# A change to a kernel

A Trainium2 kernel in Tile. Each change is traced through the code before it is run; then its result is given, and at the end why.

## The inputs

From the reference program:

~~~python
D_MODEL = 1024
BATCH = 1
SEQ = 512
DEPTH = 2
CHUNK = 64
D_CONV = D_MODEL // 4
CONV_WIDTH = 31
SB_HEAD_DIM = 64
D_SB = D_MODEL // 2
N_SB_HEADS = D_SB // SB_HEAD_DIM
RET_HEAD_DIM = 64
D_RET = D_MODEL // 4
N_RET_HEADS = D_RET // RET_HEAD_DIM
D_MIX = D_CONV + D_SB + D_RET
D_IN_PROJ = 2 * D_CONV + 3 * D_SB + 4 * D_RET
D_FF = ((8 * D_MODEL // 3 + 127) // 128) * 128
Q_BLOCK = 128
ROPE_BASE = 10000.0
EPS = 1e-6
DEPTH_2 = 1
MLA_WIDTH = D_MODEL // 2
MLA_V_DIM = 64
MLA_HEADS = MLA_WIDTH // MLA_V_DIM
MLA_QK_NOPE = 64
MLA_QK_ROPE = 32
MLA_Q_RANK = D_MODEL // 4
MLA_KV_RANK = D_MODEL // 8
ROPE_THETA = 10000.0
GDN_WIDTH = D_MODEL // 4
GDN_HEAD_DIM = 64
GDN_HEADS = GDN_WIDTH // GDN_HEAD_DIM
GDN_CONV = 4
POOL_WIDTH = D_MODEL - MLA_WIDTH - GDN_WIDTH
POOL_WINDOWS = (2, 4, 8, 16)
POOL_GROUPS = 4
POOL_GROUP_DIM = POOL_WIDTH // POOL_GROUPS
MIX_WIDTH = MLA_WIDTH + GDN_WIDTH + POOL_WIDTH
IN_PROJ_DIM = sum(IN_SIZES)
N_GROUPS = 4
EXPERTS_PER_GROUP = 8
def setup_inputs(seed=0):
    out = dict(first_inputs(seed))
    for name, value in second_inputs(seed + 1).items():
        if name != "x":
            out[name + "_2"] = value
    return out
def setup_inputs(seed=0):
    import zlib
    import numpy as np
    out = dict(_drawn_inputs(seed))
    spreads = {}
    factors = {'ffn1_norm': 2.707,
     'conv_ln_g': 4.112,
     'conv_ln_b': 4.161,
     'ret_norm_g': 4.755,
     'ffn2_norm': 3.888,
     'mla_q_norm_2': 8.0,
     'mla_kv_norm_2': 6.815,
     'gdn_out_norm_2': 17.42,
     'pool_scale_2': 9.701,
     'router_b_group_2': 26.716,
     'router_b_expert_2': 6.724}
    for name, (base, spread) in spreads.items():
        noise = np.random.default_rng([zlib.crc32(name.encode()), seed]).standard_normal(out[name].shape)
        drawn = base * np.exp(spread * noise) if base else spread * noise
        out[name] = __import__('jax').numpy.asarray(drawn.astype(out[name].dtype))
    for name, factor in factors.items():
        out[name] = (out[name] * factor).astype(out[name].dtype)
    return out
~~~

## The kernel

This version passes the check below. Parts that the changes do not touch are left out, as marked.

~~~python
import math
from contextlib import ExitStack
import numpy as np
import concourse.bass as bass
import concourse.tile as tile
from concourse import mybir
F32 = mybir.dt.float32
F32R = mybir.dt.float32r
I32 = mybir.dt.int32
BF16 = mybir.dt.bfloat16
AF = mybir.ActivationFunctionType
ALU = mybir.AluOpType
AX = mybir.AxisListType
PSUM = bass.MemoryType.PSUM
ALPHA = 2.0 ** 0.25
S, D, FF = 512, 1024, 2816
KT = D // 128
NJ = FF // 128
CHUNKS = [(0, 6), (6, 6), (12, 6), (18, 4)]
EPS, LN_EPS = 1e-6, 1e-5
NRAW, NRAW2 = 14, 1
W2RAW, T1BUFS, WBUFS = 2, 2, 5
ORDER = [(e + d, i) for e in range(33) for d, r in ((0, range(4)), (-1, range(4, 6))) if 0 <= e + d < 32 for i in r]
def pack_cols(w, cols):
    return np.ascontiguousarray(w[:, cols].reshape(-1, 128, len(cols)).transpose(1, 0, 2)).reshape(128, -1)
def prep(inp):
# ... lines 27 to 93 left out
    o["small2"] = np.ascontiguousarray(np.concatenate([
        gc, col(b["mla_q_norm"][0], 2), col(b["mla_kv_norm"][0], 1), col(b["pool_scale"][0], 2),
        col(np.tile(b["gdn_out_norm"][0], 2), 1), row(b["gdn_a_log"][0]), row(b["gdn_dt_bias"][0])], axis=1))
# ... lines 97 to 139 left out
    m, same = q, q // 64 == k // 64
# ... lines 141 to 153 left out
class Build:
    def __init__(self, ctx, tc, I, out, stop=None, start=None):
        self.start = start
        self.ctx, self.tc, self.nc, self.I, self.out, self.stop = ctx, tc, tc.nc, I, out, stop
        self.n, self.nload, self.raws = 0, 0, []
        ec = ctx.enter_context
        self.const = ec(tc.tile_pool(name="const", bufs=1))
        self.xp = ec(tc.tile_pool(name="xp", bufs=1))
    marks = []
    def mark(self, s):
        self.marks.append((self.n, s))
    def uid(self, s):
        self.n += 1
        return f"{s}_{self.n}"
    def wtile(self, src, width):
        nc = self.nc
        raw = self.wp.tile([128, 2048], F32, tag="raw", name=self.uid("raw"))
        hi = self.wp.tile([128, 2048], F32R, tag="whi", name=self.uid("whi"))
        lo = self.wp.tile([128, 2048], F32R, tag="wlo", name=self.uid("wlo"))
        nc.sync.dma_start(raw[:, :width], src)
        nc.scalar.activation(hi[:, :width], raw[:, :width], AF.Copy)
        nc.vector.tensor_tensor(lo[:, :width], raw[:, :width], hi[:, :width], op=ALU.subtract)
        return hi, lo
    def mm3(self, ps, wh, wl, xh, xl, start, stop):
        mm = self.nc.tensor.matmul
        mm(ps, wh, xh, start=start, stop=False)
        mm(ps, wh, xl, start=False, stop=False)
        mm(ps, wl, xh, start=False, stop=stop)
    def setup(self):
        nc, I = self.nc, self.I
        self.x = []
        for kt in range(KT):
            t = self.xp.tile([128, S], F32, tag="x", name=f"x{kt}", bufs=8)
            nc.sync.dma_start(t, I["xT"][:, kt * S:(kt + 1) * S])
            self.x.append(t)
        self.g = self.const.tile([128, 56], F32, name="norm_g")
        nc.sync.dma_start(self.g, I["norm_g"])
        self.ones = self.const.tile([128, 128], F32, name="ones")
        nc.vector.memset(self.ones, 1.0)
        c = self.const.tile([128, 256], F32, name="c128")
        nc.sync.dma_start(c, I["c128"][:, 0:256])
        self.ident, self.bones = c[:, 0:128], c[:, 128:256]
        self.sbmask_b, self.mmask_b, self.ident_b = (self.const.tile([128, 128], BF16, name=n) for n in ("sbmask", "mmask", "ident_b"))
        with self.tc.tile_pool(name="masks", bufs=1) as p:
# ... lines 198 to 201 left out
        self.mod = self.const.tile([128, 48], F32, name="mod")
        self.dram = self.ctx.enter_context(self.tc.tile_pool(name="dram", bufs=1, space=bass.MemoryType.DRAM))
        self.modd = self.dram.tile([48, 128], F32, name="modd")
        self.yd = self.dram.tile([48 * 64, D], F32, name="yd")
        self.bmod = self.const.tile([128, 48], F32, name="bmod")
        nc.sync.dma_start(self.bmod, I["b_mod"])
        self.eps = self.const.tile([128, 1], F32, name="eps")
        nc.vector.memset(self.eps, EPS)
    def setup2(self):
        nc, I = self.nc, self.I
        self.const2 = self.ctx.enter_context(self.tc.tile_pool(name="const2", bufs=1, reuse_waits="tile"))
        self.lneps = self.const2.tile([128, 1], F32, name="lneps")
        nc.vector.memset(self.lneps, LN_EPS)
        self.ones_b = self.const2.tile([128, 128], BF16, name="ones_b")
        nc.gpsimd.memset(self.ones_b, 1.0)
        self.tri_b = self.const2.tile([128, 128], BF16, name="tri_b")
        c = self.const2.tile([128, 255], F32, name="crt")
# ... lines 219 to 222 left out
        tile = lambda n, w, dt=F32: self.const2.tile([128, w], dt, name=n)
# ... lines 224 to 226 left out
    def rms_split(self, ni, fp):
# ... lines 228 to 230 left out
        for kt in range(KT):
            x, g = self.x[kt], self.g[:, ni * KT + kt:ni * KT + kt + 1]
            h = self.rp.tile([128, S], F32R, tag="xg", name=self.uid("xh"))
            lo = self.rp.tile([128, S], F32R, tag="xg", name=self.uid("xl"))
# ... lines 235 to 238 left out
            sq = fp.tile([128, S], F32, tag="t0", name=self.uid("sq"))
# ... lines 240 to 242 left out
            else:
                n = fp.tile([128, S], F32, tag="t1", name=self.uid("ssq"))
                nc.gpsimd.tensor_tensor(n, ssq, sq, op=ALU.add)
                ssq = n
        tot = self.ps.tile([128, S], F32, tag="o", name=self.uid("tot"), bufs=1)
        nc.tensor.matmul(tot, self.ones, ssq, start=True, stop=True)
        r = fp.tile([128, S], F32, tag="r", name=self.uid("r"), bufs=1)
        self.rsqrt(r, tot, 1.0 / D, self.eps, EPS, fp)
        return xh, xl, r
    def rsqrt(self, r, src, scale, eps_ap, eps, fp, tags=("t2", "t3"), tb=1):
        nc, shape = self.nc, list(r.shape)
        std = fp.tile(shape, F32, tag=tags[0], name=self.uid("std"), bufs=tb)
        nc.scalar.activation(std, src, AF.Sqrt, bias=eps_ap[:shape[0]], scale=scale)
        y = fp.tile(shape, F32, tag=tags[1], name=self.uid("y"), bufs=tb)
        nc.vector.tensor_scalar(y, src, scale, eps, op0=ALU.mult, op1=ALU.add)
        r0 = std
        nc.vector.reciprocal(r0, std)
        nc.vector.tensor_tensor(y, y, r0, op=ALU.mult)
        nc.vector.tensor_tensor(y, y, r0, op=ALU.mult)
        nc.vector.tensor_scalar(y, y, -0.5, 1.5, op0=ALU.mult, op1=ALU.add)
        nc.vector.tensor_tensor(r, r0, y, op=ALU.mult)
    def ffn(self, fi, ni):
        nc, tc, I = self.nc, self.tc, self.I
        with tc.tile_pool(name=self.uid("ffn"), bufs=2, reuse_waits="tile") as fp:
            xh, xl, r = self.rms_split(ni, fp)
            acts = {}
            def up(j):
                wh, wl = self.wtile(I["ffn_win"][fi, j], 2048)
                gp = self.ps.tile([128, S], F32, tag="mm", name=self.uid("gp"))
                up_ = self.ps.tile([128, S], F32, tag="mm", name=self.uid("up"))
# ... lines 273 to 276 left out
                gs = fp.tile([128, S], F32, tag="t0", name=self.uid("gs"))
                nc.vector.tensor_tensor(gs, gp, r, op=ALU.mult)
                s = fp.tile([128, S], F32, tag="t1", name=self.uid("s"))
                nc.scalar.activation(s, gs, AF.Silu)
                us = fp.tile([128, S], F32, tag="us", name=self.uid("us"))
                nc.vector.tensor_tensor(us, up_, r, op=ALU.mult)
                a = fp.tile([128, S], F32, tag="av", name=self.uid("a"))
                nc.vector.tensor_tensor(a, s, us, op=ALU.mult)
                acts[j] = self.split(a)
            def down(ci):
                j0, n = CHUNKS[ci]
                for mp in range(4):
                    src = I["ffn_wo6"][fi, ci * 4 + mp] if n == 6 else I["ffn_wo4"][fi, mp]
                    wh, wl = self.wtile(src, n * 256)
                    for q in range(2):
                        p = self.ps.tile([128, S], F32, tag="mm", name=self.uid("dp"))
                        for i in range(n):
                            c = slice(i * 256 + q * 128, i * 256 + q * 128 + 128)
                            ah, al = acts[j0 + i]
                            self.mm3(p, wh[:, c], wl[:, c], ah, al, i == 0, i == n - 1)
                        x = self.x[mp * 2 + q]
                        nc.vector.scalar_tensor_tensor(x, p, 0.5, x, op0=ALU.mult, op1=ALU.add)
# ... lines 299 to 307 left out
    def split(self, a):
        nc = self.nc
        h = self.rp.tile([128, S], F32R, tag="a", name=self.uid("ah"))
        lo = self.rp.tile([128, S], F32R, tag="a", name=self.uid("al"))
        nc.scalar.activation(h, a, AF.Copy)
        nc.vector.tensor_tensor(lo, a, h, op=ALU.subtract)
        return h, lo
    def load(self, pool, tag, shape, src, **kw):
        t = pool.tile(shape, F32, tag=tag, name=self.uid(tag), **kw)
        self.nc.sync.dma_start(t, src)
        return t
    def proj(self, src, xh, xl, order=range(KT)):
        wh, wl = self.wtile(src, 2048)
        out = [self.ps.tile([128, S], F32, tag="mm", name=self.uid("pj")) for _ in range(2)]
        for kt in range(KT):
            for q in range(2):
                c = slice(kt * 256 + q * 128, kt * 256 + q * 128 + 128)
                self.mm3(out[q], wh[:, c], wl[:, c], xh[kt], xl[kt], kt == 0, kt == KT - 1)
        return out
    def split_ps(self, p):
        nc = self.nc
        h = self.rp.tile([128, S], F32R, tag="a", name=self.uid("yh"))
        lo = self.rp.tile([128, S], F32R, tag="a", name=self.uid("yl"))
        nc.scalar.activation(h, p, AF.Copy)
        nc.vector.tensor_tensor(lo, p, h, op=ALU.subtract)
        return h, lo
    def mixer(self, l, ni):
        nc, tc, I, ps = self.nc, self.tc, self.I, self.ps
        mm, V, A, G = nc.tensor.matmul, nc.vector, nc.scalar, nc.gpsimd
        with tc.tile_pool(name=self.uid("mix"), bufs=2, reuse_waits="tile") as fp:
            def T(tag, shape=(128, S), dt=F32, **kw):
                return fp.tile(list(shape), dt, tag=tag, name=self.uid(tag), **kw)
# ... lines 340 to 342 left out
            rt = ps.tile([128, 4], F32, tag="o", name=self.uid("rt"), bufs=1)
# ... lines 344 to 348 left out
            def qk(i):
                pq, pk = self.proj(I["mix_win"][l, i], xh, xl)
                q, k = T("q"), T("k")
                V.scalar_tensor_tensor(q, pq, 0.125, r, op0=ALU.mult, op1=ALU.mult)
                V.tensor_tensor(k, pk, r, op=ALU.mult)
                return q, k
            def vproj():
                out = [ps.tile([128, S], F32, tag="mm", name=self.uid("pv")) for _ in range(4)]
# ... lines 357 to 369 left out
            def rvproj():
                wh, wl = self.wtile(I["mix_win"][l, 10], 2048)
                v = T("rv", (128, 4 * 256), bufs=1)
                for t in range(4):
                    ts = slice(t * 128, t * 128 + 128)
                    p = ps.tile([128, 256], F32, tag="mm", name=self.uid("prv"))
# ... lines 376 to 382 left out
            UNITS = [u for b in range(2) for u in ([(b, 3, 0)], [(b, 2, 0), (b, 0, 384)], [(b, 1, 0)])]
            def sb_weights(q, k):
                ws = {}
                for unit in UNITS:
                    z = ps.tile([128, S], F32, tag="z", name=self.uid("z"), bufs=2)
# ... lines 388 to 405 left out
            TUNITS = [[(0, 0, 0)], [(0, 1, 0), (0, 3, 384)], [(1, 0, 0)], [(1, 1, 0), (1, 3, 384)], [(0, 2, 0), (1, 2, 256)]]
            RUNITS = [u for b in range(2) for u in ([(b, 0, 0)], [(b, 1, 0), (b, 3, 384)], [(b, 2, 0)])]
            def sb_pair(i, q, k, v):
                ws = sb_weights(q, k)
                o = ps.tile([128, S], F32, tag="o", name=self.uid("sbo"), bufs=1)
                seen = {0: 0, 1: 0}
                for unit in TUNITS:
                    p = ps.tile([128, S], F32, tag="wt", name=self.uid("wtp"), bufs=1)
# ... lines 414 to 426 left out
            def conv(ci):
                pa, pb = self.proj(I["mix_win"][l, 6 + ci], xh, xl)
                bs, sg, vp = T("t0"), T("t1"), T("vp", (128, S + 30))
                V.tensor_tensor(bs, pb, r, op=ALU.mult)
                A.activation(sg, bs, AF.Sigmoid)
                V.tensor_tensor(sg, sg, r, op=ALU.mult)
                G.memset(vp[:, 0:30], 0.0)
                V.tensor_tensor(vp[:, 30:], pa, sg, op=ALU.mult)
                acc = T("acc")
                return vp, acc
            def taps(ci, vp, acc, k0, k1):
                for k in range(k0, k1):
                    w = cw[:, ci * 31 + k:ci * 31 + k + 1]
                    if k == 0:
                        V.tensor_scalar(acc, vp[:, 0:S], w, cb[:, ci:ci + 1], op0=ALU.mult, op1=ALU.add)
                    else:
                        V.scalar_tensor_tensor(acc, vp[:, k:k + S], w, acc, op0=ALU.mult, op1=ALU.add)
            def conv_norm(acc):
                mu = ps.tile([128, S], F32, tag="o", name=self.uid("mu"), bufs=1)
# ... lines 446 to 452 left out
                var = ps.tile([128, S], F32, tag="o", name=self.uid("var"), bufs=1)
# ... lines 454 to 464 left out
            def rot(p, cs, sn, tag):
                x, w = T("t0"), T("t1")
                V.tensor_tensor(x, p, r, op=ALU.mult)
                for b in range(4):
                    d, s = b * 32, (b ^ 1) * 32
                    V.tensor_copy(w[d:d + 32], x[s:s + 32])
                V.tensor_tensor(w, w, sn, op=ALU.mult)
                V.tensor_tensor(x, x, cs, op=ALU.mult)
                o = T(tag)
                V.tensor_tensor(o, x, w, op=ALU.add)
                return o
            def ret_qk(i, cs, sn):
                pq, pk = self.proj(I["mix_win"][l, 8 + i], xh, xl)
                return rot(pq, cs, sn, "q"), rot(pk, cs, sn, "k")
            def ret_pair(i, q, k, v):
                dec = [self.load(fp, "dec", [128, S], I["decay"][2 * i + b]) for b in range(2)]
                o = ps.tile([128, S], F32, tag="o", name=self.uid("ro"), bufs=1)
                seen = {0: 0, 1: 0}
                for unit in RUNITS:
                    z = ps.tile([128, S], F32, tag="z", name=self.uid("rz"), bufs=2)
# ... lines 485 to 494 left out
                mu = ps.tile([128, S], F32, tag="o", name=self.uid("rmu"), bufs=1)
# ... lines 496 to 499 left out
                var = ps.tile([128, S], F32, tag="o", name=self.uid("rvar"), bufs=1)
# ... lines 501 to 505 left out
            def gate():
                out = []
                for p in self.proj(I["mix_win"][l, 11], xh, xl):
                    g, sg = T("acc"), T("t0")
                    V.tensor_tensor(g, p, r, op=ALU.mult)
                    A.activation(sg, g, AF.Sigmoid)
                    V.tensor_tensor(g, g, sg, op=ALU.mult)
                    out.append(g)
                return out
# ... lines 515 to 543 left out
            for mp in range(4):
                wh, wl = self.wtile(I["mix_wout"][l, mp], 2048)
                for q in range(2):
                    p = ps.tile([128, S], F32, tag="mm", name=self.uid("op"))
# ... lines 548 to 552 left out
    def mod_step(self, fp, i):
        nc = self.nc
        if i < 8:
            if i == 0:
                self.zero = fp.tile([128, D], F32, tag="zero", name="zero", bufs=1)
                nc.gpsimd.memset(self.zero, 0.0)
            nc.sync.dma_start(self.yd[2048 + i * 128:2048 + i * 128 + 128, :], self.zero)
        if i % 24 == 0:
            c = fp.tile([128, D], F32, tag="wm", name=self.uid("craw"), bufs=2)
            nc.sync.dma_start(c, self.I["c"].broadcast_to([128, D]))
            self.cact = fp.tile([128, D], F32, tag="cact", name=self.uid("cact"), bufs=1)
# ... lines 564 to 567 left out
    def mod_end(self):
        V = self.nc.vector
        V.tensor_tensor(self.mod, self.mod, self.bmod, op=ALU.add)
        for sec in (1, 2, 4, 5):
            m = self.mod[:, sec * 8:sec * 8 + 8]
            V.tensor_scalar(m, m, 1.0, None, op0=ALU.add)
        p = self.ps.tile([48, 128], F32, tag="wt", name="modT", bufs=1)
        self.nc.tensor.transpose(p, self.mod, self.ident)
        row = self.rp.tile([128, S], F32, tag="a", name="modrow")
        V.tensor_copy(row[0:48, 0:128], p)
        self.nc.sync.dma_start(self.modd, row[0:48, 0:128])
    def wsplit(self, src, hi, lo):
        raw = self.w2.tile([128, S], F32, tag="raw", name=self.uid("raw2"), bufs=W2RAW)
        self.nc.sync.dma_start(raw, src)
        self.nc.scalar.activation(hi, raw, AF.Copy)
        self.nc.vector.tensor_tensor(lo, raw, hi.bitcast(F32), op=ALU.subtract)
    def wtile2(self, src, width=1024):
        hi, lo = (self.w2.tile([128, 1024], F32R, tag=t, name=self.uid(t + "2")) for t in ("whi", "wlo"))
        for c in range(0, width, S):
            self.wsplit(src[:, c:c + S], hi[:, c:c + S], lo[:, c:c + S])
        return hi, lo
    def ytile(self, dt=F32R):
        return self.yp.tile([128, S], dt, tag="y", name=self.uid("y2"), bufs=28)
    def split2(self, src, scale=None, to=None):
        nc = self.nc
        h, lo = to or (self.ytile(), self.ytile())
        if scale is None:
            nc.scalar.activation(h, src, AF.Copy)
            nc.vector.tensor_tensor(lo, src, h.bitcast(F32), op=ALU.subtract)
        else:
            nc.scalar.activation(h, src, AF.Copy, scale=scale)
            nc.vector.scalar_tensor_tensor(lo, src, scale, h.bitcast(F32), op0=ALU.mult, op1=ALU.subtract)
        return h, lo
    def second(self):
        nc, tc, I = self.nc, self.tc, self.I
        mm, V, A, G = nc.tensor.matmul, nc.vector, nc.scalar, nc.gpsimd
        ec = self.ctx.enter_context
        TP = lambda name, **kw: tc.tile_pool(name=name, bufs=2, reuse_waits="tile", **kw)
# ... lines 606 to 608 left out
        ps = self.st2.enter_context(tc.tile_pool(name="ps2", bufs=1, space=PSUM, reuse_waits="tile"))
        ds = ExitStack()
        dp = ds.enter_context(TP("gdn"))
        def P(tag, shape=(128, S)):
            return ps.tile(list(shape), F32, tag=tag, name=self.uid("p" + tag), bufs=2)
        def T(tag, shape=(128, S), dt=F32, pool=dp, **kw):
            return pool.tile(list(shape), dt, tag=tag, name=self.uid(tag), **kw)
# ... lines 616 to 628 left out
        y = [None] * 8
        def token_rsqrt(ssq, scale, pool=dp):
            p, r4 = P("z", (128, 4)), T("r4", (128, 4))
            for t in range(4):
                mm(p[:, t:t + 1], ssq[:, t * 128:t * 128 + 128], self.ones[:, 0:1], start=True, stop=True)
            self.rsqrt(r4, p, scale, self.eps, EPS, pool, tags=("s8a", "s8b"), tb=2)
            b = P("z")
            for t in range(4):
                mm(b[:, t * 128:t * 128 + 128], r4[:, t:t + 1].to_broadcast([128, 128]), self.ident, start=True, stop=True)
            return r4, b
# ... lines 639 to 648 left out
        _, rb = token_rsqrt(ssq, 1.0 / D)
# ... lines 650 to 666 left out
        def proj(i):
            wh, wl = self.wtile2(I["win2"][i])
            p = P("mm")
            for kt in range(KT):
                c = slice(kt * 128, kt * 128 + 128)
                self.mm3(p, wh[:, c], wl[:, c], hh[kt], hl[kt], kt == 0, kt == KT - 1)
            return p
# ... lines 674 to 677 left out
        def cols4(t, i):
            v = t.rearrange("p (t i b) -> p t i b", t=4, i=2)[:, :, i, :]
            return v[:, :, :, None].to_broadcast([128, 4, 2, 64])
# ... lines 681 to 737 left out
            def feat(src, tag):
                pt = P("g")
                for t in range(4):
                    nc.tensor.transpose(pt[:, t * 128:t * 128 + 128], src[:, t * 128:t * 128 + 128], self.ident)
                d = T(tag)
                A.activation(d, pt, AF.Copy)
                return d
# ... lines 745 to 825 left out
        GT = lambda tag, shape=(128, S), **kw: T(tag, shape, pool=gp, **kw)
        state = [None]
        Q, AL, U, W, oh = {}, {}, {}, {}, {}
        def gdn_scores(t):
# ... lines 830 to 835 left out
            QK, AT = GT("QK"), GT("Y")
# ... lines 837 to 855 left out
        def gdn_level(t, l):
# ... lines 857 to 860 left out
            Y = GT("Y")
# ... lines 862 to 875 left out
        def gdn_solve(t):
            QK, H = Q[t], t // 2
# ... lines 878 to 880 left out
            UW = GT("UW")
# ... lines 882 to 891 left out
            MB = []
            for c in range(2):
# ... lines 894 to 899 left out
                M, B = GT("M", (64, 256)), GT("B", (64, 256))
# ... lines 901 to 907 left out
            for c in range(2):
                M, B = MB[c]
# ... lines 910 to 920 left out
            for n, (b, i) in enumerate(bi):
                rows = slice(64 * b, 64 * b + 64)
                mm(po[rows, hs(i)], u(n), QK[:, hs(n)], start=i == 0, stop=False, skip_group_check=True)
                for c in range(2):
                    if old[c] is not None:
                        mm(po[rows, i * 128 + c * 64:i * 128 + c * 64 + 64], old[c][:, h6(n)],
                           qp[:, n * 128 + c * 64:n * 128 + c * 64 + 64], start=False, stop=False, skip_group_check=True)
            for i in range(2):
                if t % 2 == 0:
                    oh[H, i] = GT("o", (128, 256))
                A.activation(oh[H, i][:, t % 2 * 128:t % 2 * 128 + 128], po[:, hs(i)], AF.Copy)
        def gdn_out(H):
            p = P("g", (128, 8))
            for i in range(2):
                sq = T("t0")[:, 0:256]
                A.activation(sq, oh[H, i], AF.Square)
                for j in range(2):
                    c = (i * 2 + j) * 2
                    mm(p[:, c:c + 2], sq[:, j * 128:j * 128 + 128], self.bones[:, 0:128:64], start=True, stop=True)
            rs = T("r8", (128, 8))
            self.rsqrt(rs, p, 1.0, self.eps, EPS, dp, tags=("s8a", "s8b"), tb=2)
            p = P("g")
            for c in range(4):
                for b in range(2):
                    mm(p[64 * b:64 * b + 64, c * 128:c * 128 + 128], rs[:, c * 2 + b:c * 2 + b + 1].to_broadcast([128, 64]),
                       self.ident, start=True, stop=True)
            hs2 = slice(H * 256, H * 256 + 256)
# ... lines 948 to 959 left out
        def gdn(H):
            t0 = 2 * H
            self.mark('scores')
            gdn_scores(t0)
            gdn_scores(t0 + 1)
            self.mark('levels')
            for l in range(1, 6):
                gdn_level(t0, l)
                gdn_level(t0 + 1, l)
            self.mark('solve')
            gdn_solve(t0)
            gdn_solve(t0 + 1)
# ... lines 972 to 988 left out
        wk = [fp.tile([128, S], F32R, tag=t, name=self.uid(t), bufs=1) for t in ("wkh", "wkl")]
        self.wsplit(I["w_ukv"][0], *wk)
        vt = []
        for t in range(4):
            p = P("mm")
            ts = slice(t * 128, t * 128 + 128)
            mm(p, ckv[0][:, ts], wv[0][:, 0:S], start=True, stop=False)
            mm(p, ckv[1][:, ts], wv[0][:, 0:S], start=False, stop=False)
            mm(p, ckv[0][:, ts], wv[1][:, 0:S], start=False, stop=True)
            v = self.ytile(F32)
            A.activation(v, p, AF.Copy, scale=rkvt[:, t:t + 1])
            vt.append(v)
        wq = [None]
        QU = {0: [[(0, 0), (1, 128)]], 1: [[(2, 0)], [(3, 0)]]}
        KU = {0: [[(0, 0), (1, 256)]], 1: [[(0, 0), (1, 256)], [(2, 0), (3, 256)]]}
        def mla_pair(hp, H):
            ws = {}
            nk, hs2 = 256 * (H + 1), slice(H * 256, H * 256 + 256)
            for b in range(2):
# ... lines 1008 to 1020 left out
                for unit in QU[H]:
                    z = P("z")
                    w = T("w", pool=fp, bufs=WBUFS)
                    for qb, c0 in unit:
                        n, q0 = (qb + 1) * 128, qb % 2 * 128
                        mm(z[:, c0:c0 + n], q[:, q0:q0 + 128], k[:, 0:n], start=True, stop=False)
                        mm(z[:, c0 + n - 128:c0 + n], self.ident_b, self.mmask_b, start=False, stop=True)
                    for qb, c0 in unit:
                        n, s1 = (qb + 1) * 128, slice(qb, qb + 1)
                        V.tensor_reduce(mx[:, s1], z[:, c0:c0 + n], axis=AX.X, op=ALU.max, negate=True)
                        A.activation(w[:, c0:c0 + n], z[:, c0:c0 + n], AF.Exp, bias=mx[:, s1], accum_out=sm_[:, s1])
                        V.reciprocal(ri[:, s1], sm_[:, s1])
                        V.tensor_scalar(w[:, c0:c0 + n], w[:, c0:c0 + n], ri[:, s1], None, op0=ALU.mult)
# ... lines 1034 to 1053 left out
        NT = lambda tag, shape=(128, 256), dt=F32, **kw: T(tag, shape, dt, pool=h2p, **kw)
        sums = {}
        def out_proj(H, between=None):
            hs2 = slice(H * 256, H * 256 + 256)
            s, st = None, self.ytile(F32)
            for m in range(8):
                wh, wl = self.wtile2(I["wout2"][m])
                if between:
                    self.loads(2 if m < 7 else NRAW - 14 + 8)
                    if m == 2:
                        between()
                p = P("mm", (128, 256))
                for n, kt in enumerate((6, 7, 0, 1, 2, 4, 5, 3)):
                    c = slice(kt * 128, kt * 128 + 128)
                    self.mm3(p, wh[:, c], wl[:, c], *(t[:, hs2] for t in y[kt]), n == 0, n == 7)
                x = self.x[m][:, hs2]
                V.scalar_tensor_tensor(x, p, self.mod[:, 16 + m:17 + m], x, op0=ALU.mult, op1=ALU.add)
                if 0 < m < 7:
                    n = st[:, m % 2 * 256:m % 2 * 256 + 256]
                    G.tensor_tensor(n, s, x, op=ALU.add)
                    s = n
# ... lines 1075 to 1078 left out
        def router_consts():
            V.tensor_tensor(col(g2b2, 0), col(gb, 0), col(self.mod, 4), op=ALU.mult)
            V.tensor_tensor(col(g2b2, 1), col(gb, 1), col(self.mod, 4), op=ALU.mult)
            V.tensor_tensor(col(g2b2, 1), col(g2b2, 1), col(self.mod, 3), op=ALU.add)
            p = P("z", (128, 36))
            for m in range(8):
                mm(p, g2b2[:, 8 + m:9 + m].to_broadcast([128, 128]), wr[:, m * 36:m * 36 + 36], start=m == 0, stop=m == 7)
            V.tensor_tensor(c2b, c2b, p, op=ALU.add)
            for m in range(8):
                V.tensor_scalar(wr[:, m * 36:m * 36 + 36], wr[:, m * 36:m * 36 + 36], g2b2[:, m:m + 1], None, op0=ALU.mult)
        def layer_norm1(H):
            hs2 = slice(H * 256, H * 256 + 256)
            mu, var, L = P("wt", (128, 256)), P("z", (128, 256)), P("z", (36, 256))
            mm(mu, self.ones, sums[H], start=True, stop=False)
            mm(mu, self.ones, self.x[7][:, hs2], start=False, stop=True)
            for m in range(8):
                x = self.x[m][:, hs2]
# ... lines 1096 to 1106 left out
            for j in range(2):
                nc.tensor.transpose(pt[:, j * 96:j * 96 + 96], lt[:, j * 128:j * 128 + 128], self.ident[0:96, 0:96])
            rs, lg = NT("rs", (128, 2), bufs=1), NT("lg", (128, 72), bufs=1)
            self.rsqrt(rs, pt[:, 64:192:96], 1.0 / D, self.lneps, LN_EPS, h2p, tags=("bsa", "bsb"))
            for j in range(2):
                V.scalar_tensor_tensor(lg[:, j * 36:j * 36 + 36], pt[:, j * 96:j * 96 + 36], rs[:, j:j + 1], c2b, op0=ALU.mult, op1=ALU.add)
            rb = P("z", (128, 256))
            for j in range(2):
                mm(rb[:, j * 128:j * 128 + 128], rs[:, j:j + 1].to_broadcast([128, 128]), self.ident, start=True, stop=True)
            self.route(H, lg, NT, P)
            for m in range(8):
                x = self.x[m][:, hs2]
                V.tensor_tensor(x, x, rb, op=ALU.mult)
        def h2_parts(H):
            hs2 = slice(H * 256, H * 256 + 256)
            for half in range(2):
                h = []
                for m in range(half * 4, half * 4 + 4):
                    h.append(T("h2", (128, 256), pool=h2p, bufs=8))
                    A.activation(h[-1], self.x[m][:, hs2], AF.Identity, scale=g2b2[:, m:m + 1], bias=g2b2[:, 8 + m:9 + m])
                for j in range(2):
                    pt = P("g")
                    for q in range(4):
                        nc.tensor.transpose(pt[:, q * 128:q * 128 + 128], h[q][:, j * 128:j * 128 + 128], self.ident)
                    hh, hl = (t[2 * H + j][:, half * 512:half * 512 + 512] for t in (self.hh, self.hl))
                    A.activation(hh, pt, AF.Copy)
                    V.tensor_tensor(hl, pt, hh.bitcast(F32), op=ALU.subtract)
# ... lines 1134 to 1154 left out
        hp = ec(tc.tile_pool(name="h2", bufs=4, reuse_waits="tile"))
        self.hh = [hp.tile([128, D], F32R, tag="hh", name=f"hh{t}") for t in range(4)]
        self.hl = [hp.tile([128, D], F32R, tag="hl", name=f"hl{t}") for t in range(4)]
        self.rawp = ec(tc.tile_pool(name="raw", bufs=NRAW, reuse_waits="tile"))
# ... lines 1159 to 1164 left out
        def between():
            self.mark('ln0')
            router_consts()
            layer_norm1(0)
            self.mark('out1')
# ... lines 1170 to 1177 left out
    def route(self, H, lg, T, P):
        nc = self.nc
        mm, V, A = nc.tensor.matmul, nc.vector, nc.scalar
        N = lambda n, dt=F32: T(f"rt{n}", (128, 2 * n), dt, bufs={1: 8, 4: 3, 8: 6, 32: 1}[n])
        v = lambda t, n: t.rearrange("p (t c) -> p t c", t=2)
        up = lambda t, n: t[:, :, None].to_broadcast([128, 2, n])
        def first_max(x3, n):
            m, d, eq, mv = N(1), N(n), N(n), N(1)
            V.reduce_max(m, x3, axis=AX.X)
            V.tensor_tensor(v(d, n), x3, up(m, n), op=ALU.subtract)
            V.scalar_tensor_tensor(v(eq, n), v(d, n), 0.0, self.down[:, None, 8 - n:8].to_broadcast([128, 2, n]),
                                   op0=ALU.is_ge, op1=ALU.mult)
            V.reduce_max(mv, v(eq, n), axis=AX.X)
            V.tensor_tensor(v(eq, n), v(eq, n), up(mv, n), op=ALU.is_equal)
            return d, eq
        def total(t, n):
            s = N(1)
            V.reduce_sum(s, v(t, n), axis=AX.X)
            return s
# ... lines 1197 to 1205 left out
        _, o2 = first_max(v(d2, 8), 8)
        hs = slice(H * 64, H * 64 + 64)
        for k, o in enumerate((o1, o2)):
            V.tensor_tensor(self.OH[k][:, hs].rearrange("p (t g e) -> p t g e", t=2, g=4), og4,
                            v(o, 8)[:, :, None, :].to_broadcast([128, 2, 4, 8]), op=ALU.mult)
        V.tensor_tensor(self.ohs[:, hs], self.OH[0][:, hs], self.OH[1][:, hs], op=ALU.add)
        rank = P("wt", (128, 64))
        for t in range(2):
            for s in range(2 * H + t + 1):
                mm(rank[:, t * 32:t * 32 + 32], self.ones_b if s < 2 * H + t else self.tri_b, self.ohs[:, s * 32:s * 32 + 32],
                   start=s == 0, stop=s == 2 * H + t)
        V.tensor_tensor(self.sk[:, hs], rank, self.ohs[:, hs], op=ALU.mult)
# ... lines 1218 to 1223 left out
        V.reciprocal(se, se)
        V.tensor_tensor(v(ex, 8), v(ex, 8), up(se, 8), op=ALU.mult)
        pk = []
        for o in (o1, o2):
# ... lines 1228 to 1230 left out
        V.tensor_tensor(den, pk[0], pk[1], op=ALU.add)
        V.reciprocal(den, den)
        V.tensor_tensor(den, den, gp, op=ALU.mult)
        for k in range(2):
            V.tensor_tensor(self.wgt.rearrange("p (t k) -> p t k", k=2)[:, 2 * H:2 * H + 2, k], pk[k], den, op=ALU.mult)
    def addresses(self, T, P):
        nc = self.nc
        mm, V = nc.tensor.matmul, nc.vector
        B = lambda n, w, dt=F32: T("ad_" + n, (128, w), dt, bufs=1)
        cnt = P("aT", (128, 32))
        for t in range(4):
            mm(cnt, self.ones_b, self.ohs[:, t * 32:t * 32 + 32], start=t == 0, stop=t == 3)
# ... lines 1243 to 1245 left out
        V.tensor_tensor(f, c[:, :, None].to_broadcast([128, 32, 7]), self.over[:, None, :].to_broadcast([128, 32, 7]), op=ALU.is_gt)
        nb, incl, ds = B("nb", 32), B("incl", 32), B("dsel", 32)
        V.reduce_sum(nb, f, axis=AX.X)
        V.tensor_tensor_scan(incl, self.ones[:, 0:32], nb, 0.0, op0=ALU.mult, op1=ALU.add)
        V.tensor_copy(self.ovn, incl[:, 31:32])
        V.tensor_tensor(ds, incl, nb, op=ALU.subtract)
        V.tensor_tensor(ds, ds, self.iota32, op=ALU.subtract)
        V.tensor_scalar(ds, ds, 31.0, None, op0=ALU.add)
        f = big.rearrange("p (i e) -> p i e", e=32)
        up = lambda v: v[:, None, :].to_broadcast([128, 16, 32])
        V.tensor_tensor(f, up(incl), self.iota16[:, :, None].to_broadcast([128, 16, 32]), op=ALU.is_le)
        ov = B("ov", 16)
        V.reduce_sum(ov, f, axis=AX.X)
        V.tensor_scalar(ov, ov, 31.0, None, op0=ALU.min)
        V.tensor_copy(self.ove, ov)
        V.tensor_tensor(f, f, up(nb), op=ALU.mult)
        V.reduce_sum(ov, f, axis=AX.X)
        V.tensor_tensor(ov, self.iota16, ov, op=ALU.subtract)
        V.tensor_scalar(self.ovs, ov, 64.0, 64.0, op0=ALU.mult, op1=ALU.add)
        re = {}
        for n, src in (("r", self.r1), ("e", self.iota32), ("d", ds)):
            re[n] = B("re" + n, 8)
            for k in range(2):
                m = big[:, k * 128:k * 128 + 128].rearrange("p (t e) -> p t e", t=4)
                s = src.rearrange("p (t e) -> p t e", t=4) if n == "r" else src[:, None, :].to_broadcast([128, 4, 32])
                V.tensor_tensor(m, self.OH[k].rearrange("p (t e) -> p t e", t=4), s, op=ALU.mult)
                V.reduce_sum(re[n].rearrange("p (t k) -> p t k", k=2)[:, :, k], m, axis=AX.X)
# ... lines 1273 to 1275 left out
        V.tensor_scalar(rb, ri, 6, None, op0=ALU.logical_shift_right)
        V.tensor_scalar(rl, ri, 63, None, op0=ALU.bitwise_and)
# ... lines 1278 to 1283 left out
        V.scalar_tensor_tensor(lf, rf, 64.0, lf, op0=ALU.mult, op1=ALU.add)
        V.tensor_copy(self.addr, lf)
    def loads(self, n):
        for _ in range(n):
            i = self.nload
            self.nload += 1
            if i < len(ORDER):
                k, src = i % (NRAW + 14 + NRAW2), self.I["w_moe"][ORDER[i]]
                if NRAW <= k < NRAW + 14:
                    raw = [self.ytile(F32) for _ in range(2)]
                    for c in range(2):
                        self.nc.sync.dma_start(raw[c], src[:, c * S:c * S + S])
                else:
                    pool, bufs = (self.rawp, NRAW) if k < NRAW else (self.ep, NRAW2)
                    t = pool.tile([128, 1024], F32, tag="raw", name=self.uid("raw"), bufs=bufs)
                    self.nc.sync.dma_start(t, src)
                    raw = [t[:, 0:S], t[:, S:1024]]
                self.raws.append(raw)
    def moe(self):
        self.mark('moe')
        nc, tc, I = self.nc, self.tc, self.I
        mm, V, A, G = nc.tensor.matmul, nc.vector, nc.scalar, nc.gpsimd
        ps = self.ctx.enter_context(tc.tile_pool(name="ps3", bufs=1, space=PSUM, reuse_waits="tile"))
        ep = self.ep = self.ctx.enter_context(tc.tile_pool(name="moe", bufs=2, reuse_waits="tile"))
        def P(tag, shape=(128, S)):
            return ps.tile(list(shape), F32, tag=tag, name=self.uid("p" + tag), bufs=2)
        def T(tag, shape, dt=F32, **kw):
            return ep.tile(list(shape), dt, tag=tag, name=self.uid(tag), **kw)
# ... lines 1312 to 1315 left out
        def weights(i):
            return self.raws.pop(0)
        def onehot(sk, n):
            oh = T(f"onehot{n}", (128, 4 * n * 64), F32R, bufs=1)
            o4 = oh.rearrange("p (t e s) -> p t e s", t=4, e=n)
            for t in range(4):
                V.tensor_tensor(o4[:, t], self.iota64[:, None, :].to_broadcast([128, n, 64]),
                                sk(t)[:, :, None].to_broadcast([128, n, 64]), op=ALU.is_equal)
            return oh
        def gather(oh, n, kp):
            w = n * 64
            p = P("x", (128, 2 * w))
            for q in range(2):
                for t in range(4):
                    for h in (self.hh, self.hl):
                        kt = kp * 2 + q
                        mm(p[:, q * w:(q + 1) * w], h[t][:, kt * 128:kt * 128 + 128], oh[:, t * w:(t + 1) * w],
                           start=t == 0 and h is self.hh, stop=t == 3 and h is self.hl)
            x = T(f"x{n}", (128, 2 * w), bufs=8 if n == 4 else 4)
            A.activation(x, p, AF.Copy)
            return x
        def up(weights, x, n, e):
            p = P("up", (128, 256))
            for i in range(4):
                w = weights(i)
# ... lines 1341 to 1349 left out
        def down(weights, a, dst, queues=(G, G)):
            pt = P("aT", (128, 128))
            nc.tensor.transpose(pt, a, self.ident)
            at = T("aT", (128, 128))
            A.activation(at, pt, AF.Copy)
            p = P("y")
            for q in range(2):
                w = weights(4 + q)
                for c in range(2):
                    mm(p[64 * c:64 * c + 64], at[:, q * 64:q * 64 + 64], w[c], start=q == 0, stop=q == 1)
            yv = T("yv", (128, S))
            V.tensor_tensor(yv, p, gt2, op=ALU.mult)
            for c in range(2):
                queues[c].dma_start(dst[:, c * 512:c * 512 + 512], yv[64 * c:64 * c + 64])
        raw = lambda name: self.rawp.tile([128, D], F32, tag="raw", name=self.uid(name), bufs=NRAW)
        x = oh = prev = None
        for e in range(32):
            b, i = divmod(e, 4)
            sk = lambda b: lambda t: self.sk[:, t * 32 + b * 4:t * 32 + b * 4 + 4]
            if e == 0:
                oh = onehot(sk(0), 4)
                x = [gather(oh, 4, kp) for kp in range(4)]
            if i == 0 and b < 7:
                oh = onehot(sk(b + 1), 4)
            if e == 1:
                self.addresses(T, P)
            if i == 2 and b < 7:
                nx = [gather(oh, 4, kp) for kp in range(2)]
            if i == 3 and b < 7:
                nx += [gather(oh, 4, kp) for kp in range(2, 4)]
            if e == 31:
                gl, bl = raw("lnrow"), raw("lnrow")
                for r, t in enumerate((gl, bl)):
                    nc.sync.dma_start(t, I["ln_rows"][r:r + 1].broadcast_to([128, D]))
                xt = [raw("xt") for _ in range(4)]
                aI, dw = T("aI", (128, 128), bufs=1), T("onehot4", (128, 8 * 128), bufs=1)
                V.tensor_scalar(aI, self.ident, ALPHA, None, op0=ALU.mult)
                for c in range(8):
                    V.tensor_scalar(dw[:, c * 128:c * 128 + 128], self.ident, self.wgt[:, c:c + 1], None, op0=ALU.mult)
            a = up(weights, x, 4, i)
            self.loads(4)
            if i == 3 and b < 7:
                x = nx
            if prev:
                down(*prev)
                self.loads(2)
            prev = weights, a, self.yd[e * 64:e * 64 + 64]
        down(*prev, queues=(G, nc.sync))
        for t in range(4):
            for half in range(2):
                p = P("x")
                for q in range(4):
                    mm(p[:, q * 128:q * 128 + 128], self.x[half * 4 + q][:, t * 128:t * 128 + 128], aI, start=True, stop=True)
                A.activation(xt[t][:, half * S:half * S + S], p, AF.Copy)
        self.further(T, onehot, gather, up, down)
        yk = []
        for c in range(8):
            yk.append(raw("yk"))
            G.indirect_dma_start(out=yk[c], out_offset=None, in_=self.yd,
                                 in_offset=bass.IndirectOffsetOnAxis(ap=self.addr[:, c:c + 1], axis=0))
        for t in range(4):
            p = [P(("x", "up", "aT", "y")[t]) for _ in range(2)]
            for half in range(2):
                c = slice(half * S, half * S + S)
                for k in range(2):
                    mm(p[half], dw[:, (t * 2 + k) * 128:(t * 2 + k) * 128 + 128], yk[t * 2 + k][:, c], start=k == 0, stop=k == 1)
            st, mv, o = T("bst", (128, 2, 6)), T("bmv", (128, 2)), xt[t]
            for half in range(2):
                c = slice(half * S, half * S + S)
                V.tensor_tensor(o[:, c], p[half], o[:, c], op=ALU.add)
                V.bn_stats(st[:, half], o[:, c])
            V.bn_aggr(mv, st)
            rs, nb = T("brs", (128, 1)), T("bnb", (128, 1))
            self.rsqrt(rs, mv[:, 1:2], 1.0, self.lneps, LN_EPS, ep, tags=("bsa", "bsb"), tb=2)
            V.scalar_tensor_tensor(nb, mv[:, 0:1], -1.0, rs, op0=ALU.mult, op1=ALU.mult)
            A.activation(o, o, AF.Identity, scale=rs, bias=nb)
            V.tensor_tensor(o, o, gl, op=ALU.mult)
            for half, E in enumerate((V, G)):
                c = slice(half * S, half * S + S)
                E.tensor_tensor(o[:, c], o[:, c], bl[:, c], op=ALU.add)
                nc.sync.dma_start(self.out[0, t * 128:t * 128 + 128, c], o[:, c])
    def further(self, T, onehot, gather, up, down):
        nc, I = self.nc, self.I
        n = nc.values_load(self.ovn[0:1, 0:1], min_val=0, max_val=15)
        with self.tc.For_i(0, n, 1) as i:
            e = nc.values_load(self.ove[0:1, bass.ds(i, 1)], min_val=0, max_val=31)
            def weights(j):
                raw = self.rawp.tile([128, 1024], F32, tag="raw", name=self.uid("raw"), bufs=NRAW)
                nc.sync.dma_start(raw, I["w_moe"][bass.ds(e, 1), j].rearrange("o p c -> p (o c)"))
                return raw[:, 0:S], raw[:, S:1024]
            sh = T("sh", (128, 4))
            nc.vector.tensor_scalar(sh, self.sk.rearrange("p (t e) -> p t e", t=4)[:, :, bass.ds(e, 1)].rearrange("p t o -> p (t o)"),
                                    self.ovs[:, bass.ds(i, 1)], None, op0=ALU.subtract)
            oh = onehot(lambda t: sh[:, t:t + 1], 1)
            x = [gather(oh, 1, kp) for kp in range(4)]
            down(weights, up(weights, x, 1, 0), self.yd.rearrange("(b s) d -> b s d", s=64)[bass.ds(i + 32, 1)].rearrange("o s d -> s (o d)"))
    def dump_x(self):
        for kt in range(KT):
            self.nc.sync.dma_start(self.I["dbg"][:, kt * S:(kt + 1) * S], self.x[kt])
    def run(self):
# ... lines 1450 to 1452 left out
        if self.start:
            with self.tc.tile_pool(name="modp", bufs=2) as fp:
                for m in range(48):
                    self.mod_step(fp, m)
        self.wp = first.enter_context(self.tc.tile_pool(name="wp", bufs=2))
        self.rp = first.enter_context(self.tc.tile_pool(name="rp", bufs=16))
        self.ps = first.enter_context(self.tc.tile_pool(name="ps", bufs=4, space=PSUM))
        for l in range(0 if self.start else 2):
            for i, f in enumerate((lambda: self.ffn(2 * l, 3 * l), lambda: self.mixer(l, 3 * l + 1),
                                   lambda: self.ffn(2 * l + 1, 3 * l + 2))):
                f()
# ... lines 1464 to 1470 left out
        if self.stop == "y2":
            with self.tc.tile_pool(name="dbg", bufs=2) as dp:
                for kt in range(8):
                    t = dp.tile([128, S], F32, name=f"dbg{kt}", tag="dbg")
# ... lines 1475 to 1482 left out
def build(tc, I, out, stop=None, start=None):
    with ExitStack() as ctx:
        Build(ctx, tc, I, out, stop, start).run()
def kernel(**inputs):
    import concourse.bacc as bacc
    from concourse.bass_utils import run_bass_kernel_spmd
    arrays = {f"in_{n}_dram": v for n, v in prep(inputs).items()}
    nc = bacc.Bacc("TRN2", target_bir_lowering=False, num_devices=1)
    I = {n[3:-5]: nc.dram_tensor(n, v.shape, mybir.dt.from_np(v.dtype), kind="ExternalInput").ap()
         for n, v in arrays.items()}
    out = nc.dram_tensor("out_0_dram", (1, S, D), F32, kind="ExternalOutput").ap()
    with tile.TileContext(nc) as tc:
        build(tc, I, out)
    r = run_bass_kernel_spmd(nc, [arrays], core_ids=[0])
    return r.results[0]["out_0_dram"]
~~~

## The check

Each version is built for the chip and then run in the instruction-level simulator with its race detector on. The run must end, and the outputs must be finite and agree with the reference within bounds. A version can fail by a data race, a semaphore race, a deadlock, NaN or inf, wrong values, a read of memory that it has not written, or a refusal by the build. The simulator fills memory that was never written with NaN and refuses most reads of bytes that still belong to an earlier tile. Tile gives a tile its slot at its first write; tiles of one tag take their slots in the order in which the code first writes them, while other ready work may be reordered; a deadlock over slots is found when the kernel is built.

## Change 1, to the kernel above

~~~diff
--- before.py
+++ after.py
@@ -1381,7 +1381,6 @@
                 gl, bl = raw("lnrow"), raw("lnrow")
                 for r, t in enumerate((gl, bl)):
                     nc.sync.dma_start(t, I["ln_rows"][r:r + 1].broadcast_to([128, D]))
-                xt = [raw("xt") for _ in range(4)]
                 aI, dw = T("aI", (128, 128), bufs=1), T("onehot4", (128, 8 * 128), bufs=1)
                 V.tensor_scalar(aI, self.ident, ALPHA, None, op0=ALU.mult)
                 for c in range(8):
@@ -1395,38 +1394,38 @@
                 self.loads(2)
             prev = weights, a, self.yd[e * 64:e * 64 + 64]
         down(*prev, queues=(G, nc.sync))
-        for t in range(4):
+        def residual(t):
+            p = [P(("x", "up", "aT", "y")[t % 2 * 2 + half]) for half in range(2)]
             for half in range(2):
-                p = P("x")
                 for q in range(4):
-                    mm(p[:, q * 128:q * 128 + 128], self.x[half * 4 + q][:, t * 128:t * 128 + 128], aI, start=True, stop=True)
-                A.activation(xt[t][:, half * S:half * S + S], p, AF.Copy)
+                    mm(p[half][:, q * 128:q * 128 + 128], self.x[half * 4 + q][:, t * 128:t * 128 + 128], aI, start=q == 0, stop=False,
+                       skip_group_check=True)
+            return p
+        acc = [residual(0), residual(1)]
         self.further(T, onehot, gather, up, down)
         yk = []
         for c in range(8):
             yk.append(raw("yk"))
             G.indirect_dma_start(out=yk[c], out_offset=None, in_=self.yd,
                                  in_offset=bass.IndirectOffsetOnAxis(ap=self.addr[:, c:c + 1], axis=0))
+        acc += [residual(2), residual(3)]
         for t in range(4):
-            p = [P(("x", "up", "aT", "y")[t]) for _ in range(2)]
+            st, mv, o, p = T("bst", (128, 2, 6)), T("bmv", (128, 2)), raw("o"), acc[t]
             for half in range(2):
                 c = slice(half * S, half * S + S)
                 for k in range(2):
-                    mm(p[half], dw[:, (t * 2 + k) * 128:(t * 2 + k) * 128 + 128], yk[t * 2 + k][:, c], start=k == 0, stop=k == 1)
-            st, mv, o = T("bst", (128, 2, 6)), T("bmv", (128, 2)), xt[t]
-            for half in range(2):
-                c = slice(half * S, half * S + S)
-                V.tensor_tensor(o[:, c], p[half], o[:, c], op=ALU.add)
-                V.bn_stats(st[:, half], o[:, c])
+                    mm(p[half], dw[:, (t * 2 + k) * 128:(t * 2 + k) * 128 + 128], yk[t * 2 + k][:, c], start=False, stop=k == 1,
+                       skip_group_check=True)
+                V.bn_stats(st[:, half], p[half])
             V.bn_aggr(mv, st)
             rs, nb = T("brs", (128, 1)), T("bnb", (128, 1))
             self.rsqrt(rs, mv[:, 1:2], 1.0, self.lneps, LN_EPS, ep, tags=("bsa", "bsb"), tb=2)
             V.scalar_tensor_tensor(nb, mv[:, 0:1], -1.0, rs, op0=ALU.mult, op1=ALU.mult)
-            A.activation(o, o, AF.Identity, scale=rs, bias=nb)
-            V.tensor_tensor(o, o, gl, op=ALU.mult)
-            for half, E in enumerate((V, G)):
+            for half in range(2):
                 c = slice(half * S, half * S + S)
-                E.tensor_tensor(o[:, c], o[:, c], bl[:, c], op=ALU.add)
+                A.activation(o[:, c], p[half], AF.Identity, scale=rs, bias=nb)
+                V.tensor_tensor(o[:, c], o[:, c], gl[:, c], op=ALU.mult)
+                (V if half and t > 1 else G).tensor_tensor(o[:, c], o[:, c], bl[:, c], op=ALU.add)
                 nc.sync.dma_start(self.out[0, t * 128:t * 128 + 128, c], o[:, c])
     def further(self, T, onehot, gather, up, down):
         nc, I = self.nc, self.I
~~~

### Trace

1. The diff, hunk by hunk.
   - At `e == 31`, `xt = [raw("xt") for _ in range(4)]` goes, so four tiles of tag `raw` in `rawp` (NRAW = 14 slots) disappear.
   - `residual(t)` replaces the copy loop. It takes two PSUM tiles of tags `("x","up","aT","y")[t % 2 * 2 + half]`, writes four column quarters into each and leaves the groups open.
   - `acc = [residual(0), residual(1)]` stands before `further`. `acc += [residual(2), residual(3)]` stands after the eight gathers.
   - In the last loop, `p = acc[t]`, `o = raw("o")`, and the two `dw` matmuls use `start=False`. `bn_stats` reads PSUM.
   - The final activation reads `p[half]`, and the rest goes by halves, with the bias add on G or V.

2. PSUM slots. `P` allocates with `bufs=2` under tags x, up, aT and y, and every tile fills or pads to one 2 KiB bank, so 4 × 2 = 8 banks.
   - t=0: `0 % 2 * 2 + half` = 0, 1, giving x and up.
   - t=1: 2, 3, giving aT and y.
   - t=2: x and up again. t=3: aT and y again.
   - After all four, each tag holds exactly two live tiles, all 8 banks. In the last loop neither `rsqrt` nor any other printed line calls `P`. Nothing more is needed there.

3. Does `further` starve while `acc[0]` and `acc[1]` hold one slot of every tag? Its calls, one trip:
   - `gather(oh, 1, kp)` for kp 0..3, each with one `P("x", (128, 128))`, copied out by `A.activation(x, p, AF.Copy)` before the next needs the slot. Four tiles pass one after another through the one free x slot.
   - `up` takes `P("up", (128, 256))`. Lines 1341 to 1349 are left out; the printed part shows one tile.
   - `down` takes `P("aT")`, whose only reader is `A.activation(at, pt, AF.Copy)`, then `P("y")`, whose reader is the `gt2` multiply.
   One slot per tag suffices, provided slots come from a free pool rather than a fixed rotation; Tile allocates from the free pool. Nothing in the loop body waits for `acc`, and `acc` waits for nothing in the loop, so no cycle forms. A second trip finds the same one slot free, since each tile is consumed inside the body. With n = 0 the body is skipped and nothing differs.

4. Slots after the loop. `residual(2)` needs the second x and up slots. Their last owners are the gather tiles and the `up` tile of the loop, already read. `residual(3)` needs the second aT and y slots, in the same state. First writes per tag follow code order: x for t=0, the loop's, x for t=2. This closes.

5. Accumulation bits within `residual`. The trip for half 0, t=0 writes columns 0..127 with `start=q == 0` true, then 128..255, 256..383 and 384..511 with start false. The Trainium skill's PSUM page states that a starting matmul clears the bits of the whole 2 KiB bank over the quadrants written, and that a later matmul without it overwrites where the bit is clear. The output covers 128 partitions, so all four quadrants are cleared. The q=1..3 quarters overwrite stale contents, and then all 512 columns have their bits set. This is the idiom with one start per bank and disjoint columns.
   Could q=1 run before q=0? The operands `self.x[...]` and `aI` are final by then, so q=0 is ready no later, and the slot arrives with q=0's first write. The TensorE page says matmuls start and complete in program order, so queue order is enough. The order holds.

6. Do the bits survive until the `dw` matmuls? Between them, `further` and the other residuals start groups in other banks only, because two live tiles never share one. A clear reaches only its own bank. The last loop does `mm(p[half], dw..., yk..., start=False, stop=k == 1)` over the full 128 × 512. Every bit is set, so both products add onto ALPHA·xᵀ. The sum is ALPHA·x + w0·y0 + w1·y1, which the old code formed by a VectorE add. Only the fp32 addition order changes.

7. Operand shapes. `self.x[half*4+q][:, t*128:...]` is [feature, token] as lhsT and `aI` is ident·ALPHA, so the output is [token, feature] at column (half·4+q)·128, the same as before. Both operands are F32, as are `dw` and `yk`. `skip_group_check=True` is already an argument of matmul in `gdn_solve`.

8. The `raw` tag. Live at the end: 2 `lnrow`, 8 `yk` and 4 `o` = 14 = NRAW. Before it was 2 + 4 + 8 = 14. During `further` only 2 are held, so 12 are open to six weight tiles per trip, against 8 before. `o` is first written in the last loop after all `yk` were issued, so the order of first writes is lnrow, weights, yk, o. Must `o` for t=3 wait for something later than itself? There are 14 slots for 14 tiles, so no.

9. The removed `xt` was written by the removed copies and read only in the last loop; no printed line still names it. Old reads of `o` before the activation are gone too: `A.activation(o[:, c], p[half], ...)` writes each half, then the `gl` multiply reads it, then the `bl` add, then the DMA. Halves 0..511 and 512..1023 are both written before they are read.

10. Engines on PSUM. `V.bn_stats(st[:, half], p[half])` has one PSUM input of 512 fp32, legal for VectorE. The ACTIVATE reads PSUM and writes SBUF. G touches `o` and `bl` only, both SBUF.
    Bank collision: p[half] is written by TensorE, read by VectorE, then read by ScalarE. The last depends on `nb`, which comes from `mv`, from both `bn_stats`; the first pair is ordered by the tile's data dependency. Meanwhile TensorE works on t+1's banks, which are different ones.

11. Statistics. `st[:, 0]` and `st[:, 1]` now see the finished sums of p[0] and p[1], the values the old code put in `o`. `rs` and `nb` are as before. The result (p·rs + nb)·gl + bl is the same formula.

12. Data across the loop. `acc[0]` and `acc[1]` are written before `For_i` and read after. The default back edge drains and resets semaphores behind all-engine barriers; data in PSUM is not affected. The gathers of `yk` stay after `further`, so their order behind the `yd` writes is unchanged.

13. Weighing. No fault was found. The riskiest new access is the accumulation onto banks held open across `further`. It is closed by two live tiles having separate banks and by `start=q == 0` in `residual`. The main remaining risk is the unseen body of `up` needing two `up` slots at once. The forecast is that the version passes.

Verdict before the run: it passes the check (chance of passing: 87 in 100).

### Result

The version deadlocked.

~~~text
DeadlockException: Deadlock detected!
Tile px_3671_19311 (needed by I-19278, BassTileLoopBlock from kernel.py::1433) is waiting for a slot of tag 'x' of pool 'ps3' (bufs=2); only 1 of that tag's slots is held (by px_3665_19244), but this control-flow block can't start until as many are free as its body uses.
If the tiles on a line above must be live at the same time, raise bufs= for their tag or give some of them another tag.
  line 1493, in kernel: with tile.TileContext(nc) as tc:
~~~

## Trying a fix

The message says the `For_i` block in `further` cannot start: it reserves the slots its body uses before it begins, and tag `x` of `ps3` (`bufs=2`) has one held. By the order of `uid` calls, `px_3665` is the first tile of `residual(0)` and `px_3671` the first gather tile. The body makes four `px` tiles, so both slots are evidently wanted. `residual(0)` keeps its slot until the last loop, which follows the block. Thus `acc = [residual(0), residual(1)]` set it off; step 3's reuse of one free slot does not apply. With the loop body left as it is, a repair must leave both `x` slots free. `down` makes one `aT` and one `y`, so one residual may stay ahead on those tags; the other three must follow the block.

~~~diff
--- before.py
+++ after.py
@@ -1396,5 +1396,5 @@
         down(*prev, queues=(G, nc.sync))
         def residual(t):
-            p = [P(("x", "up", "aT", "y")[t % 2 * 2 + half]) for half in range(2)]
+            p = [P(("aT", "y", "x", "up")[t % 2 * 2 + half]) for half in range(2)]
             for half in range(2):
                 for q in range(4):
@@ -1402,5 +1402,5 @@
                        skip_group_check=True)
             return p
-        acc = [residual(0), residual(1)]
+        acc = [residual(0)]
         self.further(T, onehot, gather, up, down)
         yk = []
@@ -1409,5 +1409,5 @@
             G.indirect_dma_start(out=yk[c], out_offset=None, in_=self.yd,
                                  in_offset=bass.IndirectOffsetOnAxis(ap=self.addr[:, c:c + 1], axis=0))
-        acc += [residual(2), residual(3)]
+        acc += [residual(1), residual(2), residual(3)]
         for t in range(4):
             st, mv, o, p = T("bst", (128, 2, 6)), T("bmv", (128, 2)), raw("o"), acc[t]
~~~

Across the block only one `aT` and one `y` slot stay held; both `x` and both `up` slots are free. Afterwards the four residuals fill two slots of each tag, eight banks, with no further `P` call. `raw` still ends at 2 + 8 + 4 = 14. The main risk is that the left-out part of `up` likely uses no `aT` or `y`; if it does, the block could stall on that tag. Passing remains likely. Chance of passing: 84 in 100.

The patched version passed the check.

The run confirms that the block starts with one `aT` and one `y` slot held, and that the forecast's guess about the left-out part of `up` did no harm; the patched version was not run on a chip. The patch cures the fault for the check. It gives up building `residual(1)` ahead of the loop, and keeps the accumulation in PSUM and the removal of `xt`.

## Why change 1 failed

The rule comes from the message: the loop block claims as many slots of a tag as its body uses before it starts. The held slot could not come free first: its last readers need the `yk` gathers, which read `self.yd` after the loop has written it. Before the change, each `P("x")` was copied to `xt` ahead of `further`, so its slot came free without the loop.

On a chip. The build stops while the instructions are being ordered, so no program exists and nothing reaches a chip.

The trace in hindsight. Step 3 went wrong: "One slot per tag suffices, provided slots come from a free pool rather than a fixed rotation". It treated the `For_i` body as straight-line code whose tiles take slots one after another. Whether a control-flow block claims its slots as a unit was not checked.

The same step says that nothing in the body waits for `acc`; the block as a whole did. Its other half, that `acc` waits for nothing in the loop, holds for the writes inside `residual`, but not for the later `dw` matmuls into the same tiles, nor for the release of their slots. Counting the body's tiles per tag against `bufs=2` less the held tile, and following `acc[0]` to its last reader, shows the clash before the run. The same count allows one held `aT` and one held `y`, as in the patched version.

Step 4 takes the loop's tiles as already read, so it rests on step 3. Step 13 closed the riskiest access by bank separation and accumulation bits, which do not bear on slots, and placed the remaining risk in the body of `up`. The arithmetic of steps 2 and 8 stands.

To carry over. When a change keeps a tile live across a control-flow block such as `For_i`, compare the slots left of its tag with the slots that the body uses, rather than with the fewest it could run with. The tiles of that tag that the body opens, up to `bufs`, are a safe upper bound for that number. Then check whether the held tile's last reader depends on the block.
